# A change to a kernel

A Trainium2 kernel in raw Bass. Each change is traced through the code before it is run; then its result is given, and at the end why.

## The inputs

From the reference program:

~~~python
D_MODEL = 1024
BATCH = 1
SEQ = 256
DEPTH = 1
MIX_WIDTH = D_MODEL
RET_HEADS = 4
RET_DK = MIX_WIDTH // (2 * RET_HEADS)
RET_DV = MIX_WIDTH // (2 * RET_HEADS)
RET_WIDTH = RET_HEADS * RET_DV
RET_CHUNK = 128
DIFF_HEADS = 4
DIFF_DQK = MIX_WIDTH // (4 * DIFF_HEADS)
DIFF_DV = 2 * DIFF_DQK
DIFF_WIDTH = DIFF_HEADS * DIFF_DV
Q_BLOCK = 128
IN_SPLITS = [RET_HEADS * RET_DK, RET_HEADS * RET_DK, RET_WIDTH, RET_WIDTH,
             DIFF_HEADS * 2 * DIFF_DQK, DIFF_HEADS * 2 * DIFF_DQK, DIFF_WIDTH]
IN_COLS = sum(IN_SPLITS)
IN_OFFSETS = [int(o) for o in np.cumsum(IN_SPLITS)[:-1]]
PEER_HEADS = 8
PEER_TOPK = 16
N_KEYS = 128
N_EXPERTS = N_KEYS * N_KEYS
PEER_DQ = 256
PEER_TOKEN_BLOCK = 128
RMS_EPS = 1e-6
NEG_INF = -1e30
CHUNK = 64
EPS = 1e-6
A_HEADS = 8
A_DK = 128
A_DV = 128
A_QK = A_HEADS * A_DK
A_V = A_HEADS * A_DV
CONV_W = 4
CONV_CH = 2 * A_QK + A_V
B_HEADS = 8
B_DK = 128
B_DV = 128
B_K = B_HEADS * B_DK
B_V = B_HEADS * B_DV
P_HEADS = 8
P_DKEY = 256
def setup_inputs(seed=0):
    out = dict(first_inputs(seed))
    for name, value in second_inputs(seed + 1).items():
        if name != "x":
            out[name + "_2"] = value
    return out
def setup_inputs(seed=0):
    import zlib
    import numpy as np
    out = dict(_drawn_inputs(seed))
    spreads = {}
    factors = {'diff_lambda': 3.109,
     'a_onorm_2': 35.802,
     'b_lower_bound_2': 5.116,
     'b_onorm_2': 41.431,
     'final_norm_2': 22.877,
     'norm2_2': 13.837}
    for name, (base, spread) in spreads.items():
        noise = np.random.default_rng([zlib.crc32(name.encode()), seed]).standard_normal(out[name].shape)
        drawn = base * np.exp(spread * noise) if base else spread * noise
        out[name] = jnp.asarray(drawn.astype(out[name].dtype))
    for name, factor in factors.items():
        out[name] = (out[name] * factor).astype(out[name].dtype)
    return out
~~~

## The kernel

This version passes the check below. Parts that the changes do not touch are left out, as marked.

~~~python
import itertools
from contextlib import ExitStack
import numpy as np
import concourse.bass as bass
from concourse import mybir
F32 = mybir.dt.float32
F32R = mybir.dt.float32r
U32 = mybir.dt.uint32
ALU = mybir.AluOpType
ACT = mybir.ActivationFunctionType
AX = mybir.AxisListType.X
P = 128
T = 256
NT = 2
# ... lines 15 to 27 left out
    def wait_ge(self, sem, value):
        if self.met.get(sem, 0) < value:
            self.met[sem] = value
            if self.eng is not None:
                self.eng.wait_ge(sem, value)
# ... lines 33 to 61 left out
def build(nc, d, out):
    ctx = ExitStack()
    with ctx:
# ... lines 65 to 79 left out
        small = sb("small", 768)
        banks = ctx.enter_context(nc.psum_tensor("pb", [P, 8 * 512], F32))
        pb = [banks[:, b * 512:(b + 1) * 512] for b in range(8)]
        sems, count, at = {}, {}, {}
        def up(name, key=None, by=1):
            if name not in sems:
                sems[name] = ctx.enter_context(nc.semaphore(name))
            count[name] = count.get(name, 0) + by
            if key is not None:
                at[key] = (sems[name], count[name])
            return sems[name], by
        def on(key):
            if not counting:
                return at[key]
            return at.get(key, (None, 0))
        def last(name):
            return sems[name], count[name]
        ident = cst[:, 0:P]
        iota = cst[:, P:2 * P]
        triu = cst[:, 2 * P:3 * P]
        ones = cst[:, 3 * P:4 * P]
# ... lines 101 to 104 left out
        c_sub, c_aon, c_bon = (cols[:, 48 + k:49 + k] for k in range(3))
# ... lines 106 to 112 left out
        def region(off, n, **kw):
            a = arena[:, off:off + n]
            if kw:
                names = " ".join(kw)
                a = a.rearrange(f"p ({names} r) -> p {names} r", **kw)
            return a
# ... lines 119 to 129 left out
        TK = region(4096, 3072, t=2)
        RD = region(24576, 1024, h=4)
        BI = region(24576 + 1024, 1536, h=4)
        mix = region(8192, 2048, t=2)
# ... lines 134 to 192 left out
        lbc, oml = small[:, 376:384], small[:, 384:392]
        p2 = small[:, 392:408].rearrange("p (r h) -> p r h", r=2)
# ... lines 195 to 211 left out
        BGf = region(18432, 2048)
        ga, gb = region(0, 2048), region(12288, 2048)
        plan = []
        for name, n, whole in (("w_in", 28, 0), ("w_out", 8, 0), ("wq", 16, 0),
                               ("w_in2", 56, 0), ("wa", 4, 1), ("w_in2", 24, 0), ("wa", 4, 1), ("wb", 8, 0), ("w_out2", 8, 0),
# ... lines 217 to 223 stand in the diff
                blocks = [base + i for i in range(n)]
            plan += [(name, b, bool(whole)) for b in blocks]
        pieces = [(k, half) for k, e in enumerate(plan) if not e[2] for half in range(2)]
        pieces_of = {k: [] for k in range(len(plan))}
        for p, (k, half) in enumerate(pieces):
            pieces_of[k].append(p)
        pooled = {"w_in": (1, 3, 5, 7), "w_out": (1, 3, 5, 7), "w_in2": range(8), "wb": (0, 1, 3, 4, 5, 7),
# ... lines 231 to 234 left out
        def by_pool(p):
            name, i, _ = plan[pieces[p][0]]
            if name in ("wq", "wq2"):
# ... lines 238 to 247 left out
        for name in ("wq", "wq2"):
# ... lines 249 to 254 left out
        for name, others, order in (("wq", [k for k, e in enumerate(plan) if e[0] in ("w_in", "w_out")][14::3],
                                     (0, 3, 4, 5, 6, 1, 2)),
                                    ("wq2", [k for k, e in enumerate(plan) if e[0] == "w_out2"], range(7))):
            blocks = [k for k in held if plan[k][0] == name]
# ... lines 259 to 270 left out
        def landed(k):
            if k in held:
                return sems[f"w_held{held[k]}"], 16 if plan[k][0] == "wq" else 32
            return sems[f"w_slot{ring_no[k] % SLOTS}"], 16 * (ring_no[k] // SLOTS + 1)
        for n in range(SLOTS):
            sems[f"w_slot{n}"] = ctx.enter_context(nc.semaphore(f"w_slot{n}"))
        for n in range(len(held_at)):
            sems[f"w_held{n}"] = ctx.enter_context(nc.semaphore(f"w_held{n}"))
        bank_taken = [ctx.enter_context(nc.semaphore(f"bank_taken{b}")) for b in range(8)]
        def raw(p):
            k, half = pieces[p]
            if k in held:
                return held_at[held[k]][:, half * 512:(half + 1) * 512]
            s = (ring_no[k] % SLOTS) * 1024 + half * 512
# ... lines 285 to 287 left out
            return parts[:, s:s + 512], parts[:, s + 512:s + 1024]
        def ring_of(k):
            s = (ring_no[k] % SLOTS) * 1024
            return ring[:, s:s + 1024]
        def query_at(k):
# ... lines 293 to 299 stand in the diff
        place = {}
        def tensor_program(pq, pe):
            opened, held, uses, kept = [0], {}, [0] * 8, set()
            taken_pieces, taken_blocks = [0], [0]
            def bank(key, b=None):
                while b is None:
                    if opened[0] % 8 not in kept:
                        b = opened[0] % 8
                    opened[0] += 1
                if b in held:
                    pq.wait_ge(*on(("taken", held[b])))
                held[b] = key
                place[key] = b
                uses[b] += 1
                at[("taken", key)] = (bank_taken[b], uses[b])
                return pb[b]
            def lend(key, bs):
                for b in bs:
                    at[("before", key, b)] = on(("taken", held[b]))
                    held[b] = key
            def full(key):
                return up(f"pe_full{place[key]}", ("full", key))
# ... lines 322 to 332 left out
            def used(p, key=None):
                if key is None:
                    return up("pe_used", ("used", p))
                step = full(key)
                at[("used", p)] = at[("full", key)]
                return step
            def features(tag, src, gain_by_column=True):
                for c2 in range(4):
                    o = bank((tag, c2))
                    for cc in range(2):
                        for t in range(NT):
                            ins = pe.transpose(o[:, cc * T + t * P:cc * T + (t + 1) * P], src(t, 2 * c2 + cc), ident)
                    ins.then_inc(*full((tag, c2)))
            def by_feature(*a):
                for _ in by_feature_pieces(*a):
                    pass
            def by_feature_pieces(key, name, tag, after=None):
                o = bank(key)
                for q in range(4):
# ... lines 352 to 355 left out
                    pq.wait_ge(*on(("taken", (tag, q))))
                    for cc in range(2):
                        c = 2 * q + cc
                        for n in range(2):
                            s = slice(n * P, (n + 1) * P)
# ... lines 361 to 366 stand in the diff
                for q in range(4):
                    p, hi, lo = piece(name)
                    hi, lo = (z.rearrange("p (c n) -> p c n", c=2) for z in (hi, lo))
                    pq.wait_ge(*on(("taken", (tag, q))))
                    for cc in range(2):
                        c = 2 * q + cc
                        for t in range(NT):
                            s = slice(t * P, (t + 1) * P)
# ... lines 375 to 380 stand in the diff
                    k = taken_blocks[0]
                    assert plan[k][0] == name
                    taken_blocks[0] = k + 1
                    pq.wait_ge(*landed(k))
                    w = ring_of(k).rearrange("p (c n) -> p c n", c=4)
                    for t in range(NT):
                        for c in range(4 * half, 4 * half + 4):
# ... lines 388 to 390 left out
                    if half == 0:
                        ins.then_inc(*up("pe_whole", ("whole", k)))
                    else:
                        ins.then_inc(*full(key))
                        at[("whole", k)] = at[("full", key)]
            def turned(tag, c2, ready):
                o = bank((tag, c2))
                pq.wait_ge(*on(ready))
                for cc in range(2):
                    for t in range(NT):
                        c = 2 * c2 + cc
                        ins = pe.transpose(o[:, cc * T + t * P:cc * T + (t + 1) * P], xA[:, t, c * P:(c + 1) * P], ident)
                ins.then_inc(*full((tag, c2)))
            pq.wait_ge(*on("ld_ident"))
            for c2 in range(4):
                turned("mix", c2, ("ld_x", c2))
# ... lines 407 to 416 left out
            def turn_probs(t):
                pq.wait_ge(*on(("probs", t)))
                for h in range(4):
                    o = bank(("aT", t, h))
                    for j in range(t + 1):
                        ins = pe.transpose(o[:, j * P:(j + 1) * P], SC[:, 8 * t + 2 * h, j * P:(j + 1) * P], ident)
                    ins.then_inc(*full(("aT", t, h)))
            def values(t):
                n = P * (t + 1)
                oo = bank(("attn", t))
                for h in range(4):
                    av = region(18432 + (4 * t + h) * T, n)
                    pq.wait_ge(*on(("taken", ("aT", t, h))))
                    for j in range(t + 1):
                        ins = pe.matmul(oo[:, h * P:(h + 1) * P], av[:, j * P:(j + 1) * P],
                                        TK[:, j, 1024 + h * P:1152 + h * P], start=j == 0, stop=j == t)
                ins.then_inc(*full(("attn", t)))
            def retained():
                for h in range(4):
                    o = bank(("ret", h))
# ... lines 437 to 439 left out
            def retention(t):
                o = bank(("ry", t))
                for h in range(4):
                    z = o[:, h * P:(h + 1) * P]
                    pq.wait_ge(*on(("taken", ("ret", h))))
                    if t == 0:
                        ins = pe.matmul(z, ST[:, h, 0:P], TK[:, 0, h * P:(h + 1) * P], start=True, stop=True)
                    else:
# ... lines 448 to 454 stand in the diff
                    pq.wait_ge(*on(("mix", "diag")))
                    pq.wait_ge(*on("ld_cst"))
                    for t in range(NT):
                        ins = pe.matmul(o[:, t * P:(t + 1) * P], ones, diag[:, t, :], start=True, stop=True)
                    ins.then_inc(*full("rows_of"))
                if k == 4:
                    for key in (("dq", 0), ("dq", 1), ("dk", 0), ("dk", 1)):
                        pq.wait_ge(*on(("taken", key)))
                if k in (4, 5):
                    scores(k - 4)
                if k == 8:
# ... lines 466 to 500 stand in the diff
                        p, hi, lo = piece("w_out")
                        hi, lo = (z.rearrange("p (c n) -> p c n", c=2) for z in (hi, lo))
                        pq.wait_ge(*on(("taken", ("w_out", q))))
                        for cc in range(2):
# ... lines 505 to 509 left out
                        ins.then_inc(*used(p, ("x1", i) if q == 3 else None))
                    if half and i:
                        turned(("raw", 1), i - 1, ("taken", ("x1", i - 1)))
            def experts(e, wq):
                raw = ("raw", e)
                def item(i):
                    by_feature((wq, i), wq, raw, None if i else lambda: turned(raw, 3, ("taken", ("x1" if e == 1 else "x3", 3))))
                def keyed(i):
                    o = bank(("S", e, i))
                    pq.wait_ge(*on(("keys", e)))
                    pq.wait_ge(*on(("taken", (wq, i))))
# ... lines 521 to 572 left out
            def delta_gates():
# ... lines 574 to 588 left out
                pe.matmul(o[:, 16:32], ones, sv["g"], start=True, stop=True).then_inc(*full("G"))
# ... lines 590 to 615 left out
            for i in range(1, 4):
                by_token(("ag", i), "w_in2", "n1")
                if i == 1:
                    for q in range(4):
                        o = bank(("D", q))
                        pq.wait_ge(*on(("TG", 15)))
                        pe.matmul(o[:, :], ones, TG[:, 4 * q:4 * q + 4, :], start=True, stop=True).then_inc(*full(("D", q)))
# ... lines 623 to 787 left out
            for half in range(2):
                for i in range(4):
                    if not half:
                        x3.append(bank(("x3", i)))
                    for q in range(2 * half, 2 * half + 2):
# ... lines 793 to 801 left out
                        ins.then_inc(*used(p, ("x3", i) if q == 3 else None))
# ... lines 803 to 808 left out
        def scalar_program(aq, ac):
            pos, cut, cap = [0], [0], [mixer2]
            def ahead(n):
                pos[0] += n
                while cut[0] < min(pos[0] + PARTS, cap[0]):
                    p = cut[0]
                    aq.wait_ge(*landed(pieces[p][0]))
                    if p >= PARTS:
                        aq.wait_ge(*on(("used", p - PARTS)))
                    ac.activation(split(p)[0], raw(p), ACT.Copy).then_inc(*up("a_hi", ("hi", p)))
                    cut[0] = p + 1
            def full(key):
                return on(("full", key))
            def taken(key):
                return bank_taken[place[key]], 1
            def copy(dst, src, key):
                aq.wait_ge(*full(key))
                ac.activation(dst, src, ACT.Copy).then_inc(*taken(key))
            def half(key, n=2):
# ... lines 828 to 830 left out
            def root(dst, tag):
                aq.wait_ge(*on((tag, "mean")))
                ac.activation(dst, dst, ACT.Sqrt).then_inc(*up("a_root", (tag, "root")))
# ... lines 834 to 839 left out
            def features_hi(tag, gain, free, c2s=range(4)):
                aq.wait_ge(*on(free))
                for c2 in c2s:
                    aq.wait_ge(*full((tag, c2)))
                    for cc in range(2):
                        c = 2 * c2 + cc
                        ac.activation(xn[0][:, c, :], pb[place[tag, c2]][:, cc * T:(cc + 1) * T], ACT.Copy,
                                      scale=gain(c)).then_inc(*up("a_xh", (tag, "xh", c)))
# ... lines 848 to 860 left out
            def exps(t, js):
                n = P * (t + 1)
                mx, sm = (small[:, 24 + 32 * t + 8 * z:32 + 32 * t + 8 * z] for z in range(2))
                for j in js:
                    sc = SC[:, 8 * t + j, 0:n]
                    aq.wait_ge(*on(("least", t)))
                    ac.activation(sc, sc, ACT.Exp, bias=mx[:, j:j + 1],
                                  accum_out=sm[:, j:j + 1]).then_inc(*up("a_attn", ("exps", t, j)))
            def turned(t):
                n = P * (t + 1)
                for h in (0, 2):
                    copy(region(18432 + (4 * t + h) * T, n), pb[place["aT", t, h]][:, 0:n], ("aT", t, h))
            def evacuate(k):
                name, i = first[k]
                dst = first_dst[name]
                if i == 0 and name in ("rv", "rg", "dv"):
                    aq.wait_ge(*full((name, i)))
                    for t in range(NT):
                        ins = ac.activation(TK[:, t, dst:dst + T], half((name, i))[:, t, :], ACT.Copy,
                                            scale=scale_of["mix"][:, t:t + 1])
                    ins.then_inc(*taken((name, i)))
            for k in range(14):
                if k:
                    evacuate(k - 1)
                for q in range(4):
                    ahead(1)
                    if (k, q) == (2, 3):
                        aq.wait_ge(*on("lam_sums"))
                        ac.activation(small[:, 18:20], small[:, 16:18], ACT.Exp).then_inc(*up("a_lam", "lam_exps"))
                    if k == 6 and q >= 2:
# ... lines 891 to 916 stand in the diff
                def queried(i):
                    if i >= 2:
                        aq.wait_ge(*on(("full", ("S", e, i - 2))))
                    copy(qT[:, 2 * (i % 2):2 * (i % 2) + 2, :], half((wq, i)), (wq, i))
# ... lines 921 to 924 left out
                def keyed(i):
                    aq.wait_ge(*on((tag, "rs")))
                    aq.wait_ge(*full(("S", e, i)))
                    for t in range(NT):
                        ins = ac.activation(S[:, t, 2 * i:2 * i + 2, :], bank4(("S", e, i))[:, 2 * t:2 * t + 2, :], ACT.Copy,
                                            scale=scale_of[tag][:, t:t + 1])
                    ins.then_inc(*taken(("S", e, i)))
                def exps(j):
                    g = gate[:, j * K:(j + 1) * K]
                    aq.wait_ge(*on(("below", e, j)))
                    ac.activation(g, g, ACT.Exp, accum_out=s_sum[:, j:j + 1]).then_inc(*up("a_gate", ("gate_exps", e, j)))
                def weighted(k):
                    aq.wait_ge(*on(("dot", e, k)))
                    ac.activation(acted[:, k:k + 1], hidden[:, k:k + 1], ACT.Gelu).then_inc(*up("a_gelu", ("gelu", e, k)))
                    aq.wait_ge(*on(("gates", e, k // K)))
                    aq.wait_ge(*on(("gelu", e, k)))
                    ac.activation(weight_of[:, k:k + 1], acted[:, k:k + 1], ACT.Copy,
                                  scale=gate[:, k:k + 1]).then_inc(*up("a_weight", ("weight", e, k)))
                    if k >= 4:
                        aq.wait_ge(*on(("weighed", e, k - 4)))
                    aq.wait_ge(*on(("weight", e, k)))
                    ac.activation(diags[:, k % 4, :], ident, ACT.Copy,
                                  scale=weight_of[:, k:k + 1]).then_inc(*up("a_diag", ("diag", e, k)))
# ... lines 948 to 952 left out
                def row_root(t):
                    aq.wait_ge(*on(("row_mean", t)))
                    ac.activation(row_r[:, t, :], row_r[:, t, :], ACT.Sqrt, scale=1.0 / D).then_inc(
# ... lines 956 to 993 left out
            def scaled_hi(t, c):
                aq.wait_ge(*on(("full", ("wq", 7))))
                aq.wait_ge(*full(("n1", t, c // 2)))
                ac.activation(xn[0][:, c, t * P:(t + 1) * P], pb[place["n1", t, c // 2]][:, c % 2 * P:(c % 2 + 1) * P], ACT.Copy,
                              scale=gains["n1"][:, c:c + 1]).then_inc(*up("a_xh", ("n1", "xh", t, c)))
# ... lines 999 to 1006 left out
            def evacuate(key):
                name, i = key
                aq.wait_ge(*full(key))
                if name == "bf":
                    ac.activation(BF[:, 2 * i:2 * i + 2, :], half(key), ACT.Tanh, scale=0.5).then_inc(*taken(key))
                if name == "bq":
                    ac.activation(BQ[:, 2 * i:2 * i + 2, :], half(key), ACT.Tanh, scale=0.5).then_inc(
                        *up("a_bq", ("bq_tanh", i)))
                if name in ("bi", "ya"):
                    dst = BV if name == "bi" else YA
                    ac.activation(dst[:, :, i * T:(i + 1) * T], half(key), ACT.Copy).then_inc(*taken(key))
                if name in ("bg", "ga", "gb"):
                    dst = {"bg": BG, "ga": GA, "gb": GB}[name]
                    ac.activation(dst[:, :, i * T:(i + 1) * T], half(key), ACT.Tanh, scale=0.5).then_inc(*taken(key))
# ... lines 1021 to 1027 left out
            def delta_gates():
# ... lines 1029 to 1032 left out
                ac.activation(v2(sv["beta"]), abp[:, :, 0:8], ACT.Tanh, scale=0.5).then_inc(*up("a_delta", "beta_tanh"))
                aq.wait_ge(*on("alpha_min"))
                ac.activation(sv["t2"], sv["t2"], ACT.Exp).then_inc(*up("a_delta", "alpha_exp"))
                aq.wait_ge(*on("alpha_one"))
                ac.activation(sv["t2"], sv["t2"], ACT.Ln).then_inc(*up("a_delta", "alpha_ln"))
                aq.wait_ge(*on("ld_rows"))
                ac.activation(small[:, 320:328], r_alog, ACT.Exp).then_inc(*up("a_delta", "a_exp"))
# ... lines 1040 to 1042 left out
                ac.activation(sv["kd"], sv["kd"], ACT.Exp).then_inc(*up("a_delta", "kd"))
                ac.activation(sv["eG"], sv["G"], ACT.Exp).then_inc(*up("a_delta", "eG"))
                yield
                for s in range(16):
                    ac.activation(TG[:, s, :], triu, ACT.Copy, scale=sv["g"][:, s:s + 1]).then_inc(*up("a_delta", ("TG", s)))
# ... lines 1048 to 1056 left out
            def first_tap(i):
                key = ("conv", i)
                aq.wait_ge(*full(key))
                for cc in range(2):
                    ch = 2 * i + cc
                    ac.activation(CT[:, ch, :], half(key)[:, cc, :], ACT.Copy, scale=c_conv[:, 3, ch:ch + 1]).then_inc(
                        *up("a_taps", ("tap", i, 0, cc)))
            def conv_tanh(i):
# ... lines 1065 to 1068 left out
                ac.activation(tm, CT[:, 2 * i:2 * i + 2, :], ACT.Tanh, scale=0.5).then_inc(*up("a_conv", ("conv_tanh", i)))
# ... lines 1070 to 1081 left out
            ac.activation(p2, p2, ACT.Exp).then_inc(*up("a_lb", "lb_exps"))
# ... lines 1083 to 1098 left out
            ac.activation(DT, DT, ACT.Exp, scale=-1.0).then_inc(*up("a_delta", "D_exp"))
# ... lines 1100 to 1107 left out
            ac.activation(gate_a, AGf, ACT.Tanh, scale=0.5).then_inc(*up("a_tanh", "ag_tanh"))
# ... lines 1109 to 1119 left out
            def level_exp(lev):
                aq.wait_ge(*on(("ex", lev)))
                ac.activation(EX[lev % 2], EX[lev % 2], ACT.Exp).then_inc(*up("a_hgrn", ("ex_exp", lev)))
# ... lines 1123 to 1125 left out
            ac.activation(bff, bff, ACT.Ln).then_inc(*up("a_hgrn", "f_ln"))
# ... lines 1127 to 1144 left out
            for lev in range(NLEV):
# ... lines 1146 to 1148 left out
                if lev == 4:
# ... lines 1150 to 1152 left out
                    ac.activation(EX[1], EX[1], ACT.Exp).then_inc(*up("a_hgrn", "ends_exp"))
# ... lines 1154 to 1172 left out
        def vector_program(vq, ve):
            pos, cut, cap = [0], [0], [mixer2]
            def ahead(n):
                pos[0] += n
                while cut[0] < min(pos[0] + PARTS, cap[0]):
                    p = cut[0]
                    if not by_pool(p):
                        hi, lo = split(p)
                        vq.wait_ge(*on(("hi", p)))
                        ve.tensor_tensor(lo, raw(p), hi.bitcast(F32), ALU.subtract).then_inc(*up("v_lo", ("lo", p)))
                    cut[0] = p + 1
            def full(key):
                return on(("full", key))
            def taken(key):
                return bank_taken[place[key]], 1
            def copy(dst, src, key):
                vq.wait_ge(*full(key))
                ve.tensor_copy(dst, src).then_inc(*taken(key))
            def half(key, n=2):
# ... lines 1192 to 1194 left out
            def mean(tag, dst, scale, eps=EPS):
                ve.tensor_scalar(dst, dst, scale, eps, ALU.mult, ALU.add).then_inc(*up("v_mean", (tag, "mean")))
            def inverse_root(tag, dst):
                vq.wait_ge(*on((tag, "root")))
                ve.reciprocal(dst, dst).then_inc(*up("v_norm", (tag, "rs")))
                vq.wait_ge(*on((tag, "rs")))
            def features_lo(tag, gain, c2s=range(4)):
                for c2 in c2s:
                    vq.wait_ge(*on((tag, "xh", 2 * c2 + 1)))
                    for cc in range(2):
                        c = 2 * c2 + cc
                        ins = ve.scalar_tensor_tensor(xn[1][:, c, :], pb[place[tag, c2]][:, cc * T:(cc + 1) * T], gain(c),
                                                      xn[0][:, c, :].bitcast(F32), ALU.mult, ALU.subtract)
                    ins.then_inc(*taken((tag, c2)))
# ... lines 1209 to 1211 left out
            def head_squares(tag, o, ss, tmp, by=1.0, inner=1.0):
                ve.tensor_tensor(tmp, o, o, ALU.mult).then_inc(*up("v_norm", (tag, "sq")))
                vq.wait_ge(*on((tag, "sq")))
                ve.tensor_reduce(ss, tmp, AX, ALU.add).then_inc(*up("v_norm", (tag, "ss")))
                vq.wait_ge(*on((tag, "ss")))
                mean(tag, ss, by / P, by * inner * EPS)
            def head_scaled(tag, o, ss):
                inverse_root(tag, ss)
                ve.tensor_tensor(o, o, bc(ss, P), ALU.mult).then_inc(*up("v_norm", (tag, "normed")))
# ... lines 1221 to 1232 left out
            def residual(x, e, n):
# ... lines 1234 to 1236 left out
                for i in range(4):
# ... lines 1238 to 1240 left out
                    ve.tensor_tensor(xs, half((x, i)), xs, ALU.add).then_inc(*taken((x, i)))
# ... lines 1242 to 1253 left out
            def lam_sums():
# ... lines 1255 to 1257 left out
                ve.tensor_reduce(small[:, 16:18], lt, AX, ALU.add).then_inc(*up("v_lam", "lam_sums"))
                ve.tensor_scalar(c_sub, c_sub, 1.0 - li, None, ALU.mult).then_inc(*up("v_lam", "sub_gain"))
            def lam():
                vq.wait_ge(*on("lam_exps"))
                ve.tensor_tensor(small[:, 20:21], small[:, 19:20], small[:, 18:19], ALU.subtract).then_inc(*up("v_lam", "lam_diff"))
                vq.wait_ge(*on("lam_diff"))
                ve.tensor_scalar(small[:, 20:21], small[:, 20:21], li, None, ALU.subtract).then_inc(*up("v_lam", "lam"))
# ... lines 1265 to 1282 left out
            def factors(t):
# ... lines 1284 to 1289 left out
                ve.scalar_tensor_tensor(r[:, 0:4], sm[:, 0:8:2], small[:, 20:21], f[:, 1:8:2], ALU.mult,
# ... lines 1291 to 1297 left out
                ins.then_inc(*up("v_attn", ("probs", t)))
            def turned(t):
                n = P * (t + 1)
                for h in (1, 3):
                    copy(region(18432 + (4 * t + h) * T, n), pb[place["aT", t, h]][:, 0:n], ("aT", t, h))
# ... lines 1303 to 1309 stand in the diff
            def mean_square(key, o, ss, tmp, by=1.0):
                ve.tensor_tensor(tmp, o, o, ALU.mult).then_inc(*up("v_norm", (key, "sq")))
                vq.wait_ge(*on((key, "sq")))
                ve.tensor_reduce(ss, tmp, AX, ALU.add).then_inc(*up("v_norm", (key, "ss")))
                vq.wait_ge(*on((key, "ss")))
                mean(key, ss, by / P, by * EPS)
            def scaled_rows(key, o, ss):
                inverse_root(key, ss)
                ve.tensor_tensor(o, o, bc(ss, P), ALU.mult).then_inc(*up("v_norm", (key, "normed")))
            def head_view(t, off):
                return mix[:, t, off:off + 512].rearrange("p (h n) -> p h n", h=4)
            def decayed(h):
                key = ("ret", h)
                vq.wait_ge(*on("ld_tail"))
                vq.wait_ge(*full(key))
                ve.tensor_tensor(ST[:, h, 0:T], pb[place[key]][:, 0:T], RD[:, h, :], ALU.mult)
# ... lines 1326 to 1342 stand in the diff
                key = (name, i)
                if i == 1 and name in ("rv", "rg", "dv"):
                    vq.wait_ge(*full(key))
                    ve.tensor_tensor(TK[:, :, dst + T:dst + 2 * T], half(key), bc(scale_of["mix"], T), ALU.mult).then_inc(*taken(key))
                if name in ("dq", "dk", "rq", "rk"):
                    vq.wait_ge(*full(key))
                    ve.tensor_tensor(FT[:, dst + 2 * i:dst + 2 * i + 2, :], half(key), bm(rows_of, 2),
                                     ALU.mult).then_inc(*taken(key))
            for k in range(14):
                if k == 2:
                    copy(rows_of, pb[place["rows_of"]][:, 0:T], "rows_of")
# ... lines 1354 to 1357 left out
                for q in range(4):
# ... lines 1359 to 1370 left out
                    if (k, q) == (7, 0):
                        most(1)
                    if (k, q) in ((7, 2), (8, 1)):
                        factors(k - 7)
                    if (k, q) in ((7, 3), (8, 2)):
# ... lines 1376 to 1404 stand in the diff
                def chosen(j):
                    t, h = divmod(j, 8)
                    key = ("chosen", e, j)
                    def step(name):
# ... lines 1409 to 1466 left out
                def first_chosen():
# ... lines 1468 to 1501 left out
                    ve.tensor_copy(s_idf[:, :, fst], s_idx[:, :, fst]).then_inc(*step(("first", "idf")))
# ... lines 1503 to 1548 left out
                def gates(j):
                    g = gate[:, j * K:(j + 1) * K]
                    vq.wait_ge(*on(("gate_exps", e, j)))
                    ve.reciprocal(s_sum[:, j:j + 1], s_sum[:, j:j + 1]).then_inc(*up("v_gate", ("ginv", e, j)))
# ... lines 1553 to 1570 left out
                def added(t):
                    for hf in range(2):
                        vq.wait_ge(*on(("y", e, t) if hf == 0 else ("weighed", e, (t + 1) * 8 * K - 1)))
                        xs = xA[:, t, hf * 512:(hf + 1) * 512]
                        ve.tensor_tensor(xs, pb[place["y", e, t, hf]][:, :], xs, ALU.add).then_inc(*taken(("y", e, t, hf)))
# ... lines 1576 to 1660 left out
            def row_scaled(t):
# ... lines 1662 to 1664 left out
                ve.tensor_scalar(row_diag[:, t, :], ident, row_r[:, t, 1:2], None, ALU.mult).then_inc(
# ... lines 1666 to 1760 left out
            def finish(key):
# ... lines 1762 to 1770 left out
                if name == "bq":
                    y = BQ[:, 2 * i:2 * i + 2, :]
                    vq.wait_ge(*on(("bq_tanh", i)))
                    ve.scalar_tensor_tensor(y, y, 1.0, half(key), ALU.add, ALU.mult).then_inc(*taken(key))
# ... lines 1775 to 1824 left out
            for g in range(4):
# ... lines 1826 to 1830 left out
                ve.copy_predicated(LT[:, g], bm(ident.bitcast(U32), 4), bm(ones, 4)).then_inc(*up("v_inverse", ("M", g)))
# ... lines 1832 to 1837 left out
            def inverse_xt(lev, g):
                key, m = ("XT", lev, g), 2 ** lev
                vq.wait_ge(*full(key))
                ve.tensor_copy(odd(XT[:, g], m), pb[place[key]][:, 0:256].rearrange("p (s n m) -> p s n m", s=4, m=m)).then_inc(
# ... lines 1842 to 1895 left out
            def level_taken(lev):
                m = 2 ** lev
                mask = masks[lev].bitcast(U32).rearrange("p (n two m) -> p n two m", two=2, m=m)[:, :, 1, :]
                for q in range(2):
# ... lines 1900 to 1903 left out
                    ve.copy_predicated(to, mask.unsqueeze(1).to_broadcast([P, 8, 64 // m, m]),
                                       pb[place[key]][:, :].rearrange("p (s n m) -> p s n m", s=8, m=m)).then_inc(*taken(key))
# ... lines 1906 to 1926 left out
            vq.wait_ge(*on(("delta", "normed")))
            ve.tensor_tensor(Oflat, Oflat, AGf, ALU.mult).then_inc(*up("v_gate", "delta"))
# ... lines 1929 to 1948 left out
            for lev in range(NLEV):
                item()
                for q in range(4) if lev == 0 else ():
                    key = ("diag", q)
                    vq.wait_ge(*full(key))
                    ve.tensor_tensor(AT[:, 4 * q:4 * q + 4, :], bank4(key), bm(ident, 4), ALU.mult).then_inc(*taken(key))
# ... lines 1955 to 1972 left out
            vq.wait_ge(*on(("hgrn", "normed")))
            ve.scalar_tensor_tensor(OB, BGf, 1.0, OB, ALU.add, ALU.mult).then_inc(*up("v_gate", "hgrn"))
# ... lines 1975 to 1985 left out
            ve.scalar_tensor_tensor(ga, ga, 1.0, region(14336, 2048), ALU.add, ALU.mult).then_inc(*up("v_gate", "ga_ya"))
            vq.wait_ge(*on("ga_ya"))
            for i in range(4):
# ... lines 1989 to 1994 left out
                ve.scalar_tensor_tensor(z, z, 1.0, half(key), ALU.add, ALU.mult).then_inc(*taken(key))
                vq.wait_ge(*on(("taken", key)))
                ve.tensor_tensor(z2, z2, z, ALU.add).then_inc(*up("v_gate", ("summed", i)))
# ... lines 1998 to 2002 left out
        def gpsimd_program(gq, gp):
            pos, cut, cap = [0], [0], [mixer2]
            def ahead(n):
                pos[0] += n
                while cut[0] < min(pos[0] + PARTS, cap[0]):
                    p = cut[0]
                    if by_pool(p):
                        hi, lo = split(p)
                        gq.wait_ge(*on(("hi", p)))
                        gp.tensor_tensor(lo, raw(p), hi.bitcast(F32), ALU.subtract).then_inc(*up("g_lo", ("lo", p)))
                    cut[0] = p + 1
# ... lines 2014 to 2019 left out
            def experts(e, wq, out_features, sk, normed_rows, final_rows, rows_uv):
# ... lines 2021 to 2027 left out
                for k in range(NT * 8 * K):
                    gq.wait_ge(*on(("eidx", e, k // K if k >= 8 else "first")))
# ... lines 2030 to 2035 left out
                    gp.indirect_dma_start(lands[land_of[k]], None, rows_uv,
                                          bass.IndirectOffsetOnAxis(ap=eidx[:, k:k + 1], axis=0)).then_inc(
# ... lines 2038 to 2062 left out
        def sync_program(sq, sp):
# ... lines 2064 to 2068 left out
            for k, (name, i, whole) in enumerate(plan):
                if k in held:
                    continue
                for h in held_behind.get(k, ()):
# ... lines 2073 to 2079 left out
                    else:
                        sq.wait_ge(*on(("mix", "root")))
# ... lines 2082 to 2125 left out
def kernel(**inputs):
# ... lines 2127 to 2129 left out
    def weight(w, n):
        w = w.reshape(NC, P, -1)[:, :, :n * 256].reshape(NC, P, n, 256)
        w = w.reshape(2, 4, P, n, 256)
        return np.ascontiguousarray(w.transpose(3, 0, 2, 1, 4)).reshape(2 * n, P, 1024)
    def side_by_side(u, v):
        return np.concatenate([u.reshape(P * P, D), v.reshape(P * P, D)], axis=1)
    def keys(s):
        return np.ascontiguousarray(s.reshape(2, 8, P, P).transpose(0, 3, 1, 2)).reshape(2, P, 1024)
# ... lines 2138 to 2140 left out
    o = np.cumsum([0, 1024, 1024, 1024, 8, 8, 1024, 1024, 1024, 1024, 1024, 1024, 1024])
    part = {n: w2[:, o[i]:o[i + 1]] for i, n in enumerate(
        ("aq", "ak", "av", "beta", "alpha", "ag", "bf", "bi", "bq", "bg", "ga", "gb"))}
    main2 = np.concatenate([part[n] for n in ("aq", "ak", "av", "ag", "bf", "bq", "bi", "bg", "ga", "gb")], axis=1)
    wab = np.concatenate([part["beta"], part["alpha"]], axis=1).reshape(NC, P, 16).transpose(1, 0, 2).reshape(P, 128)
    cols = np.concatenate([
        col(a["norm_mix_g"]), col(a["norm_ffn_g"]), col(a["norm1_2"]), col(a["norm2_2"]),
        a["b_lower_bound_2"].reshape(2, 8, P).transpose(2, 0, 1).reshape(P, 16),
        col(a["diff_subln_g"]), col(a["a_onorm_2"]), col(a["b_onorm_2"]), np.zeros((P, 13), np.float32),
        a["conv_a_2"][0].reshape(4, 24, P).transpose(2, 0, 1).reshape(P, 96)], axis=1)
    rows = np.concatenate([a["a_log_2"].reshape(-1), a["dt_bias_2"].reshape(-1), a["diff_lambda"].reshape(-1)])
    head, tail = decays()
    sk2 = a["sub_keys_2"][0].transpose(1, 0, 2, 3).reshape(16, P, P)
    data = {
# ... lines 2155 to 2161 stand in the diff
        "w_out2": weight(a["w_out_2"][0], 4), "wq2": weight(a["w_pq_2"][0], 8), "sk2": keys(sk2),
        "uv2": side_by_side(a["expert_u_2"][0], a["expert_v_2"][0]),
    }
    nc = bacc.Bacc("TRN2", target_bir_lowering=False, num_devices=1, dynamic_dma_scratch_size=8192)
    arrays, aps = {}, {}
    for name, v in data.items():
        v = np.ascontiguousarray(v)
# ... lines 2169 to 2173 left out
    got = np.asarray(r.results[0]["out_0"])
    return np.ascontiguousarray(got.transpose(1, 0, 2)).reshape(1, T, D)
~~~

## The check

Each version is built for the chip and then run in the instruction-level simulator with its race detector on. The run must end, and the outputs must be finite and agree with the reference within bounds. A version can fail by a data race, a semaphore race, a deadlock, NaN or inf, wrong values, a read of memory that it has not written, or a refusal by the build. The simulator fills memory that was never written with NaN and refuses most reads of bytes that still belong to an earlier tile.

## Change 1, to the kernel above

~~~diff
--- before.py
+++ after.py
@@ -217,7 +217,7 @@
                                ("wq2", 16, 0)):
             base = sum(1 for e in plan if e[0] == name)
             if name == "w_in":
-                blocks = [*range(16, 24), *range(16), *range(24, 28)]
+                blocks = [*range(16, 24), *range(8), *range(24, 28), *range(8, 16)]
             elif name in ("w_out", "w_out2"):
                 blocks = [*range(0, 8, 2), *range(1, 8, 2)]
             else:
@@ -293,7 +293,7 @@
             return (k // K + 3, k % K) if k < 5 * K else (None, None)
         def tile_of(k):
             return k // (8 * K)
-        first = [(name, i) for name in ("dq", "dk", "rq", "rk", "rv", "rg", "dv") for i in range(2)]
+        first = [(name, i) for name in ("dq", "dk", "rq", "rk", "dv", "rv", "rg") for i in range(2)]
         first_dst = {"rq": 0, "rk": 4, "dq": 8, "dk": 12, "rv": 0, "rg": 512, "dv": 1024}
         fillers = [(name, i) for name, js in (("bf", range(4)), ("bq", range(4)), ("bi", range(4)), ("ya", (0, 1)), ("bg", range(4)),
                                               ("ga", range(4)), ("gb", range(4)), ("ya", (2, 3))) for i in js]
@@ -361,6 +361,8 @@
                             ins = mm3(o[:, n * T:(n + 1) * T], hi[:, cc, s], lo[:, cc, s], xn[0][:, c, :], xn[1][:, c, :],
                                       c == 0 and n == 0, c == NC - 1)
                     ins.then_inc(*used(p, key if q == 3 else None))
+                    if q == 1:
+                        at[("front", key)] = on(("used", p))
                     yield
             def by_token(key, name, tag):
                 o = bank(key)
@@ -375,6 +377,8 @@
                             ins = mm3(o[:, t * T:(t + 1) * T], xn[0][:, c, s], xn[1][:, c, s], hi[:, cc, :], lo[:, cc, :],
                                       c == 0 and t == 0, c == NC - 1)
                     ins.then_inc(*used(p, key if q == 3 else None))
+                    if q == 1:
+                        at[("front", key)] = on(("used", p))
             def by_token_whole(key, name, tag, lhs):
                 o = bank(key)
                 for half in range(2):
@@ -448,7 +452,19 @@
                         pe.matmul(z, ST[:, h, P:T], TK[:, 0, h * P:(h + 1) * P], start=True, stop=False)
                         ins = pe.matmul(z, ST[:, h, T:T + P], TK[:, 1, h * P:(h + 1) * P], start=False, stop=True)
                 ins.then_inc(*full(("ry", t)))
+            def mixed_features(c2s):
+                for c2 in c2s:
+                    o = bank(("w_out", c2))
+                    for cc in range(2):
+                        for t in range(NT):
+                            c = 2 * c2 + cc
+                            ins = pe.transpose(o[:, cc * T + t * P:cc * T + (t + 1) * P], mix[:, t, c * P:(c + 1) * P], ident)
+                    ins.then_inc(*full(("w_out", c2)))
             for k, (name, i) in enumerate(first):
+                if k == 13:
+                    pq.wait_ge(*on(("attended", 0)))
+                    pq.wait_ge(*on(("attended", 1)))
+                    mixed_features((0, 1))
                 (by_token if name in ("rv", "rg", "dv") else by_feature)((name, i), "w_in", "mix")
                 if k == 1:
                     o = bank("rows_of")
@@ -466,35 +482,26 @@
                     for key in (("rq", 0), ("rq", 1), ("rk", 0), ("rk", 1)):
                         pq.wait_ge(*on(("taken", key)))
                     retained()
-                if k in (9, 10):
-                    turn_probs(k - 9)
+                if k == 9:
+                    turn_probs(0)
+                    turn_probs(1)
                 if k == 10:
+                    for i in range(2):
+                        pq.wait_ge(*on(("taken", ("dv", i))))
+                    for t in range(NT):
+                        values(t)
+                if k == 12:
                     for i in range(2):
                         pq.wait_ge(*on(("taken", ("rv", i))))
                     for t in range(NT):
                         retention(t)
-            def mixed_features(c2s):
-                for c2 in c2s:
-                    o = bank(("w_out", c2))
-                    for cc in range(2):
-                        for t in range(NT):
-                            c = 2 * c2 + cc
-                            ins = pe.transpose(o[:, cc * T + t * P:cc * T + (t + 1) * P], mix[:, t, c * P:(c + 1) * P], ident)
-                    ins.then_inc(*full(("w_out", c2)))
-            pq.wait_ge(*on(("mixed", 0)))
-            pq.wait_ge(*on(("mixed", 1)))
-            mixed_features((0, 1))
-            for i in range(2):
-                pq.wait_ge(*on(("taken", ("dv", i))))
-            for t in range(NT):
-                values(t)
             x1 = []
             for half in range(2):
-                if half:
-                    pq.wait_ge(*on(("attended", 0)))
-                    pq.wait_ge(*on(("attended", 1)))
-                    mixed_features((2, 3))
                 for i in range(4):
+                    if (half, i) == (0, 3):
+                        pq.wait_ge(*on(("mixed", 0)))
+                        pq.wait_ge(*on(("mixed", 1)))
+                        mixed_features((2, 3))
                     if not half:
                         x1.append(bank(("x1", i)))
                     for q in range(2 * half, 2 * half + 2):
@@ -891,26 +898,26 @@
                         exps(0, range(4 * q - 8, 4 * q - 4))
                     if k == 7:
                         exps(1, range(2 * q, 2 * q + 2))
-                    if (k, q) in ((10, 1), (11, 1)):
-                        turned(k - 10)
-                    if (k, q) == (11, 0):
-                        copy(mix[:, 0, 0:512], pb[place["ry", 0]][:, :], ("ry", 0))
-                    if (k, q) == (11, 3):
+                    if (k, q) in ((10, 0), (10, 2)):
+                        turned(q // 2)
+                    if (k, q) == (12, 0):
                         for t in range(NT):
-                            root(small[:, 8 + 4 * t:12 + 4 * t], ("ry", t))
-                    if (k, q) == (12, 1):
-                        for t in range(NT):
-                            aq.wait_ge(*on(("taken", ("rg", 1))))
-                            aq.wait_ge(*on(("ry", t, "normed")))
-                            ac.activation(region(12288 + t * 512, 512), TK[:, t, 512:1024], ACT.Tanh,
-                                          scale=0.5).then_inc(*up("a_tanh", ("rg", "tanh", t)))
-            features_hi("w_out", lambda c: ones[:, 0:1], ("full", ("dv", 1)), (0, 1))
+                            root(small[:, 88 + 4 * t:92 + 4 * t], ("attn", t))
+                    if (k, q) == (13, 0):
+                        copy(mix[:, 0, 512:1024], pb[place["ry", 0]][:, :], ("ry", 0))
+            aq.wait_ge(*on("sub_gain"))
+            features_hi("w_out", lambda c: c_sub, ("front", ("rg", 1)), (0, 1))
             for t in range(NT):
-                ahead(1)
-                root(small[:, 88 + 4 * t:92 + 4 * t], ("attn", t))
-            ahead(6)
-            aq.wait_ge(*on("sub_gain"))
-            features_hi("w_out", lambda c: c_sub, ("full", ("dv", 1)), (2, 3))
+                root(small[:, 8 + 4 * t:12 + 4 * t], ("ry", t))
+            ahead(2)
+            for t in range(NT):
+                aq.wait_ge(*on(("taken", ("rg", 1))))
+                aq.wait_ge(*on(("attended", t)))
+                ac.activation(region(20480 + t * 512, 512), TK[:, t, 512:1024], ACT.Tanh,
+                              scale=0.5).then_inc(*up("a_tanh", ("rg", "tanh", t)))
+            ahead(2)
+            features_hi("w_out", lambda c: ones[:, 0:1], ("full", ("rg", 1)), (2, 3))
+            ahead(4)
             residual("x1", 1, 2)
             def experts(e, wq):
                 tag, x = f"ffn{e}", "x1" if e == 1 else "x3"
@@ -1303,7 +1310,7 @@
             def attended(t):
                 _, _, _, _, f, _ = attention_sizes(t)
                 key = ("attn", t)
-                r = mix[:, t, 512:1024].rearrange("p (h n) -> p h n", h=4)
+                r = mix[:, t, 0:512].rearrange("p (h n) -> p h n", h=4)
                 vq.wait_ge(*full(key))
                 ve.tensor_tensor(r, bank4(key), bc(f[:, 0:8:2], P), ALU.mult).then_inc(*taken(key))
                 vq.wait_ge(*on(("taken", key)))
@@ -1326,17 +1333,17 @@
                 ve.tensor_tensor(ST[:, h, T:T + P], pb[place[key]][:, T:T + P], RD[:, h, 0:P], ALU.mult).then_inc(*taken(key))
             def retained(t):
                 if t == 1:
-                    copy(mix[:, t, 0:512], pb[place["ry", t]][:, :], ("ry", t))
+                    copy(mix[:, t, 512:1024], pb[place["ry", t]][:, :], ("ry", t))
                 vq.wait_ge(*on(("taken", ("ry", t))))
-                mean_square(("ry", t), head_view(t, 0), small[:, 8 + 4 * t:12 + 4 * t],
+                mean_square(("ry", t), head_view(t, 512), small[:, 8 + 4 * t:12 + 4 * t],
                             region(12288 + t * 512, 512).rearrange("p (h n) -> p h n", h=4), 4.0)
             def gated(t):
-                tmp = region(12288 + t * 512, 512)
+                tmp = region(20480 + t * 512, 512)
                 vq.wait_ge(*on(("rg", "tanh", t)))
                 ve.scalar_tensor_tensor(tmp, tmp, 1.0, TK[:, t, 512:1024], ALU.add, ALU.mult).then_inc(
                     *up("v_gate", ("rg", "silu", t)))
                 vq.wait_ge(*on(("rg", "silu", t)))
-                ve.tensor_tensor(mix[:, t, 0:512], mix[:, t, 0:512], tmp, ALU.mult).then_inc(*up("v_gate", ("mixed", t)))
+                ve.tensor_tensor(mix[:, t, 512:1024], mix[:, t, 512:1024], tmp, ALU.mult).then_inc(*up("v_gate", ("mixed", t)))
             def evacuate(k):
                 name, i = first[k]
                 dst = first_dst[name]
@@ -1376,29 +1383,29 @@
                         probs(k - 7)
                     if k == 9:
                         decayed(q)
-                    if (k, q) in ((10, 1), (11, 1)):
-                        turned(k - 10)
-                    if k == 11 and q in (1, 2):
+                    if (k, q) in ((10, 0), (10, 2)):
+                        turned(q // 2)
+                    if k == 11 and q >= 2:
+                        attended(q - 2)
+                        mean_square(("attn", q - 2), head_view(q - 2, 0), small[:, 80 + 4 * q:84 + 4 * q],
+                                    region(20480 + (q - 2) * 512, 512).rearrange("p (h n) -> p h n", h=4))
+                    if (k, q) == (12, 1):
+                        for t in range(NT):
+                            scaled_rows(("attn", t), head_view(t, 0), small[:, 88 + 4 * t:92 + 4 * t])
+                            at[("attended", t)] = on((("attn", t), "normed"))
+                    if k == 13 and q in (1, 2):
                         retained(q - 1)
-                    if (k, q) == (12, 0):
-                        for t in range(NT):
-                            scaled_rows(("ry", t), head_view(t, 0), small[:, 8 + 4 * t:12 + 4 * t])
-                            at[("ry", t, "normed")] = on((("ry", t), "normed"))
-                    if k == 12 and q in (2, 3):
-                        vq.wait_ge(*on(("ry", q - 2, "normed")))
-                        gated(q - 2)
+            features_lo("w_out", lambda c: c_sub, (0, 1))
             evacuate(13)
-            features_lo("w_out", lambda c: ones[:, 0:1], (0, 1))
+            ahead(2)
             for t in range(NT):
-                attended(t)
-                mean_square(("attn", t), head_view(t, 512), small[:, 88 + 4 * t:92 + 4 * t],
-                            region(20480 + t * 512, 512).rearrange("p (h n) -> p h n", h=4))
+                scaled_rows(("ry", t), head_view(t, 512), small[:, 8 + 4 * t:12 + 4 * t])
             for t in range(NT):
-                ahead(2)
-                scaled_rows(("attn", t), head_view(t, 512), small[:, 88 + 4 * t:92 + 4 * t])
-                at[("attended", t)] = on((("attn", t), "normed"))
+                vq.wait_ge(*on((("ry", t), "normed")))
+                gated(t)
+            ahead(2)
+            features_lo("w_out", lambda c: ones[:, 0:1], (2, 3))
             ahead(4)
-            features_lo("w_out", lambda c: c_sub, (2, 3))
             residual("x1", 1, 2)
             def experts(e, wq):
                 tag = f"ffn{e}"
@@ -2155,7 +2162,7 @@
         "x": a["x"].reshape(NT, P, D).transpose(1, 0, 2), "cst": head, "tail": tail, "cols": cols,
         "rows": np.broadcast_to(rows, (P, 272)), "wab": wab,
         "fin1": np.broadcast_to(a["final_norm_g"], (P, D)), "fin2": np.broadcast_to(a["final_norm_2"], (P, D)),
-        "w_in": weight(a["w_in"][0], 14), "w_out": weight(a["w_out"][0], 4), "wq": weight(a["peer_wq"][0], 8),
+        "w_in": weight(a["w_in"][0], 14), "w_out": weight(np.roll(a["w_out"][0], 512, axis=0), 4), "wq": weight(a["peer_wq"][0], 8),
         "sk": keys(a["peer_subkeys"][0].reshape(16, P, P)), "uv": side_by_side(a["peer_u"][0], a["peer_v"][0]),
         "ffn1": np.broadcast_to(a["norm_ffn_g"], (P, D)), "ffn2": np.broadcast_to(a["norm2_2"], (P, D)),
         "w_in2": weight(main2, 40), "wa": weight(a["w_branch_a_2"][0], 4), "wb": weight(a["w_branch_b_2"][0], 4),
~~~

### Trace

1. Hunks in the diff's order.
- Plan: `w_in` blocks become 16–23, 0–7, 24–27, 8–15.
- `first`: now dq, dk, rq, rk, dv, rv, rg, with k = 8,9 for dv, 10,11 for rv, 12,13 for rg.
- `by_feature_pieces`, `by_token`: new key `("front", key)` after q = 1.
- `mixed_features` moves up and runs for (0, 1) before k = 13, behind `attended`.
- After k = 9 both `turn_probs`; after k = 10 `values`; after k = 12 `retention`; `mixed_features((2, 3))` before x1 number 3.
- Scalar: `turned` at (10,0) and (10,2), attn roots at (12,0), ry copy at (13,0), then feature halves, roots and tanh after the loop; tanh goes to region 20480.
- Vector: attention goes to mix columns 0:512, retention to 512:1024; `attended`, `scaled_rows`, `retained` and `gated` are reordered.
- Host: `w_out` rows are rolled by 512.

2. Do the block order and `first` agree? Each entry of `first` takes four pieces, which is two blocks. dq, dk, rq and rk use the first eight entries in the old order of kinds. The old list was 16–23, 0–15, 24–27, and its entries gave dq,dk = 16–23, rq,rk = 0–7, rv,rg = 8–15, dv = 24–27. The new list gives dq,dk = 16–23, rq,rk = 0–7, dv = 24–27, rv,rg = 8–15. The two lists match.

3. Does the roll agree with the swapped halves of `mix`? `np.roll(w, 512, axis=0)` puts old rows 512–1023 at 0–511. The attention half moved from columns 512–1023 to 0–511, and the gain `c_sub` moved to chunk pairs (0, 1). The values are consistent.

4. Does `("front", ("rg", 1))` protect `xn`? The projection of `("rg", 1)` reads `xn[0][:, c, s]` with c = 2q + cc, so q = 0 and 1 cover c = 0..3. The scalar features for c2 = 0, 1 write exactly c = 0..3. At q = 1 `used(p, None)` records `pe_used` on the last matmul of that piece, and the Trainium skill states that matmuls complete in program order. Vector's `xn[1]` writes wait on `(tag, "xh", ...)`, which follows that wait. The second half waits for full rg1. No overlap is left there.

5. Region 20480: mean squares are written there for attn. The tanh waits for `("attended", t)`, which is the normed step after the reduce of that scratch. The av areas end at 18432 + 2048 = 20480, so they do not meet it. Statistics columns: q = 2 gives 88:92, q = 3 gives 92:96, equal to the scalar root's slices.

6. Now the PSUM banks around the merged `turn_probs`. `bank` hands out banks round robin, and for a bank in `held` executes `pq.wait_ge(*on(("taken", held[b])))`. Counting from the first bank opened by `retained()` after k = 8 as position 0: ret0..3 take 0–3; dv1 (k = 9) takes 4; aT(0,0), aT(0,1), aT(0,2) take 5, 6, 7; aT(0,3) takes 8, which is 0 again; aT(1,0), aT(1,1), aT(1,2) take 1, 2, 3; aT(1,3) takes 4; rv0 (k = 10) takes 13, which is 5.

7. Who frees 0–4? `decayed(q)` at vector (9, q) frees ret0..3. Position 4 needs dv1 taken by vector's `evacuate(9)`. Its call is in left-out lines and its exact place is not shown, so nothing is rested on it. Even with all of these released promptly, rv0 still needs position 5.

8. Who frees position 5? Its holder is `("aT", 0, 0)`. The scalar function `turned(t)` copies `for h in (0, 2)`, so only `turned(0)` on ScalarE increments that bank's `bank_taken`. The new call is `if (k, q) in ((10, 0), (10, 2)): turned(q // 2)`. The vector side takes h = 1 and 3 only and cannot free it.

9. What precedes `turned(0)` on ScalarE? The loop body begins `for q in range(4): ahead(1)`, ahead of the `turned` branch. By hand: at (0,0) `pos` becomes 1 and cutting goes through p = PARTS, which waits on `used` 0. At (5,2), `pos` = 23 and the last cut p = 22 + PARTS waits on `used` 22. At (10,0), `pos` = 41 and p = 40 + PARTS waits on `("used", 40)`. Any unseen earlier positive `ahead` would only make the awaited piece later.

10. Could the cap `mixer2` remove the wait? Its assignment is left out, but the name and the plan place the second mixer after `w_in`, `w_out` and `wq`: (28 + 8 + 16) × 2 = 104 pieces. A cap that hid piece 40 + PARTS would need PARTS of 64 or more, and at 1024 fp32 columns per part that is 256 KiB per partition, above the 224 KiB the Trainium skill gives SBUF. The cap does not bind.

11. Which piece is 40? The plan starts with `w_in`, two halves per block, four pieces per entry, so 40 is q = 0 of k = 10, that is rv0. `by_token` executes `o = bank(key)` before its first piece. The increment of `pe_used` for piece 40 therefore sits behind TensorE's wait for aT(0,0)'s bank.

12. Could the semaphore value be met some other way? `used(p, None)` counts on `pe_used`; with three such pieces per entry, k = 0..9 give 30, and piece 40 makes 31. No earlier entry supplies that increment, and `pe_full...` uses separate names. The `met` cache skips only values already waited for, and neither value was.

13. The cycle: TensorE at rv0 waits for `bank_taken` from ScalarE's aT(0,0) copy. ScalarE waits at `ahead(1)` of (10,0) for `pe_used` = 31, and that copy comes after it in its stream. Each engine has one in-order instruction stream, so neither wait is reached around.

14. Was this absent before? Previously aT00..03 took 5, 6, 7, 0, rg0 at k = 10 took 1, and only then `turn_probs(1)` took 2, 3, 4 and 5. Piece 40 was consumed while aT(0,0) still held its bank, so `turned(0)` at (10,1), after `used` 41, was reachable. Merging the transposes ahead of k = 10 uses up the ring of eight before piece 40.

15. Could members of `kept` change the ring? Skipping any bank leaves at most seven, so aT(0,0)'s bank would be asked for even earlier, by aT(1,3), still before piece 40. The cycle holds either way.

16. Remaining places, briefly. `values` waits on both dv evacuations and on each aT copy, replacing the removed waits. `mixed_features((2, 3))` now has the `mixed` waits. `gated` now has the normed wait in its own loop. `row` and gain waits such as `sub_gain` remain before the `c_sub` features. None of these is reached before k = 10.

17. Weighing: the host reordering, the `front` guard and the scratch reuse close. The circular wait between rv0's bank and ScalarE's `ahead(1)` at (10,0) does not depend on timing and comes first. The forecast is that the kernel stops around k = 10 with TensorE and ScalarE waiting on each other, a deadlock.

Verdict before the run: it deadlocks (chance of passing: 4 in 100).

### Result

The version deadlocked.

~~~text
DeadlockException: Deadlock detected!
simulate(): machine quiescent with 33 timeline(s) still parked — deadlock:
  core 0 I-12447: parked on SemWait { wait: SyncWait { sync_type: semaphore, id: 132, ant_name: Some("a_hi"), wait_mode: sem_ge_imm, wait_value: Some(47), wait_reg: None }, receive_overhead_ns: 7 }
  core 0 I-16167: parked on SemWait { wait: SyncWait { sync_type: semaphore, id: 132, ant_name: Some("a_hi"), wait_mode: sem_ge_imm, wait_value: Some(48), wait_reg: None }, receive_overhead_ns: 35 }
[cut]
~~~

## Trying a fix

Steps 6 to 13 found it. With `PARTS` equal to 6, `a_hi` 47 is piece 46, whose split needs piece 40 used; both visible waits, 47 and 48, follow from ScalarE's stop. The second transpose group must follow `("rv", 0)`. The printed message is cut there.

~~~diff
--- before.py
+++ after.py
@@ -483,7 +483,6 @@
                         pq.wait_ge(*on(("taken", key)))
                     retained()
-                if k == 9:
-                    turn_probs(0)
-                    turn_probs(1)
+                if k in (9, 10):
+                    turn_probs(k - 9)
                 if k == 10:
                     for i in range(2):
@@ -913,4 +912,5 @@
             for t in range(NT):
                 aq.wait_ge(*on(("taken", ("rg", 1))))
+                aq.wait_ge(*on(("taken", ("rg", 0))))
                 aq.wait_ge(*on(("attended", t)))
                 ac.activation(region(20480 + t * 512, 512), TK[:, t, 512:1024], ACT.Tanh,
~~~

`("rv", 0)` now takes `("ret", 1)`'s bank, so piece 40 is used and ScalarE reaches `turned(0)`. `("aT", 1, 3)` then gets that freed bank, and `values` still follows both groups. Vector's dv1 evacuation likely precedes (10, 2). The tanh also reads ScalarE's own rg0 write, whose bank returns only at `("x1", 2)`; the added wait covers that write explicitly. Left-out regions remain the main risk. Chance of passing: 83 in 100.

The patched version passed the check.

The pass confirms that splitting the transposes removes the deadlock; it was not run on a chip. That cures the fault but gives up the merged `turn_probs` pair. The added rg0 wait was not tested alone, so its need is unproven. "must follow" is too strong: ScalarE could release aT(0,0)'s bank before its `ahead(1)`. `PARTS` equal to 6 and the place of dv1's evacuation rest on left-out lines.

## Why change 1 failed

The deciding rule comes from the code. There are eight PSUM banks, and `bank` waits for `("taken", held[b])` before reusing one. A release must not stand, in its engine's stream, behind a wait for work that needs that same bank.

Before the change, only `turn_probs(0)` ran ahead of the projection at k = 10. That projection took the bank of `("ret", 1)`, which `decayed(1)` frees, and the last transpose asked for aT(0,0)'s bank only after it.

A chip would hang too (not run), since the waits are in the program and each engine runs its own instruction stream.

The trace in hindsight. The forecast was right, and steps 6 to 13 decided it. Step 14's account of the old order also recounts, with rg0 in bank 1 and aT(1,3) in bank 5. Step 7 left `evacuate(9)` open because its call is left out, and nothing in the verdict rested on it; the patched version does need dv1's release for aT(1,2), and its pass shows that the release has come by the time aT(1,2) needs it there, a request that stands after `("rv", 0)`, but not that it came before piece 40 in the failed order. Step 10 rested on the unprinted value of `mixer2` and on a size bound for `PARTS`; the point where the run stalled supports it. Step 15's doubt over `kept` closes by arithmetic, not by the message. The trace did not examine the tanh's read of ScalarE's own rg0 write; the patched version adds a wait there.

To carry over. When a change opens more PSUM banks before a projection, walk the eight-bank ring to find whose release the next `bank` needs, then check that the releasing engine does not first wait, in `ahead` or elsewhere, for work that TensorE issues only after that `bank` call.
